# A change to a kernel

A Trainium2 kernel in raw Bass. Each change is traced through the code before it is run; then its result is given, and at the end why.

## The inputs

From the reference program:

~~~python
D_MODEL = 1024
BATCH = 1
SEQ = 256
DEPTH = 1
CHUNK = 64
D_MIX = D_MODEL
D_SSM = D_MIX // 2
SSM_GROUP = 16
N_SSM_GROUPS = D_SSM // SSM_GROUP
SSM_STATE = 64
D_ATT = D_MIX - D_SSM
HEAD_DIM = 64
N_HEADS = D_ATT // HEAD_DIM
Q_BLOCK = 128
N_EXPERTS = 64
TOP_K = 8
N_EXPERT_GROUPS = 8
TOPK_GROUPS = 4
D_EXPERT = 256
D_SHARED = 256
ROUTED_SCALE = 2.5
TOKEN_BLOCK = 128
EPS = 1e-6
DT_MIN = 1e-3
DT_MAX = 1e-1
LAMBDA_RE_MAX = -1e-4
kernel_name = "hymba_s5_stickbreak_moe_block"
_drawn_inputs = setup_inputs
def setup_inputs(seed: int = 0) -> dict:
    key = jax.random.key(seed)
    ks = jax.random.split(key, 32)
    f32 = jnp.float32
    L, G, P, H = DEPTH, N_SSM_GROUPS, SSM_STATE, SSM_GROUP
    nrm = lambda k, shape, s: jax.random.normal(k, shape, f32) * s
    gain = lambda k, shape: 1.0 + 0.01 * jax.random.normal(k, shape, f32)
    d_in = D_SSM + 3 * D_ATT
    return {
        "x": jax.random.normal(ks[0], (BATCH, SEQ, D_MODEL), f32),
        "g_mix": gain(ks[1], (L, D_MODEL)),
        "w_in": nrm(ks[2], (L, D_MODEL, d_in), D_MODEL ** -0.5),
        "lam_re": -0.5 + 0.01 * jax.random.normal(ks[3], (L, G, P), f32),
        "lam_im": jnp.pi * jnp.arange(P, dtype=f32)[None, None, :]
                  + 0.01 * jax.random.normal(ks[4], (L, G, P), f32),
        "b_re": nrm(ks[5], (L, G, P, H), (2.0 * H) ** -0.5),
        "b_im": nrm(ks[6], (L, G, P, H), (2.0 * H) ** -0.5),
        "c_re": nrm(ks[7], (L, G, H, P), (2.0 * P) ** -0.5),
        "c_im": nrm(ks[8], (L, G, H, P), (2.0 * P) ** -0.5),
        "d_skip": jax.random.normal(ks[9], (L, D_SSM), f32),
        "log_step": jax.random.uniform(ks[10], (L, G), f32, math.log(DT_MIN), math.log(DT_MAX)),
        "w_glu": nrm(ks[11], (L, D_SSM, D_SSM), D_SSM ** -0.5),
        "b_glu": nrm(ks[12], (L, D_SSM), 0.01),
        "g_q": gain(ks[13], (L, HEAD_DIM)),
        "g_k": gain(ks[14], (L, HEAD_DIM)),
        "g_out_ssm": gain(ks[15], (L, D_SSM)),
        "g_out_att": gain(ks[16], (L, D_ATT)),
        "w_out": nrm(ks[17], (L, D_MIX, D_MODEL), D_MIX ** -0.5),
        "g_ffn": gain(ks[18], (L, D_MODEL)),
        "w_router": nrm(ks[19], (L, D_MODEL, N_EXPERTS), D_MODEL ** -0.5),
        "router_bias": nrm(ks[20], (L, N_EXPERTS), 0.01),
        "e_w1": nrm(ks[21], (L, N_EXPERTS, D_MODEL, D_EXPERT), D_MODEL ** -0.5),
        "e_w3": nrm(ks[22], (L, N_EXPERTS, D_MODEL, D_EXPERT), D_MODEL ** -0.5),
        "e_w2": nrm(ks[23], (L, N_EXPERTS, D_EXPERT, D_MODEL), D_EXPERT ** -0.5),
        "s_w1": nrm(ks[24], (L, D_MODEL, D_SHARED), D_MODEL ** -0.5),
        "s_w3": nrm(ks[25], (L, D_MODEL, D_SHARED), D_MODEL ** -0.5),
        "s_w2": nrm(ks[26], (L, D_SHARED, D_MODEL), D_SHARED ** -0.5),
    }
def setup_inputs(seed=0):
    import zlib
    import numpy as np
    out = dict(_drawn_inputs(seed))
    spreads = {}
    factors = {}
    for name, (base, spread) in spreads.items():
        noise = np.random.default_rng([zlib.crc32(name.encode()), seed]).standard_normal(out[name].shape)
        drawn = base * np.exp(spread * noise) if base else spread * noise
        out[name] = __import__('jax').numpy.asarray(drawn.astype(out[name].dtype))
    for name, factor in factors.items():
        out[name] = (out[name] * factor).astype(out[name].dtype)
    return out
~~~

## The kernel

This version passes the check below. Parts that the changes do not touch are left out, as marked.

~~~python
from contextlib import ExitStack
import numpy as np
import concourse.bass as bass
from concourse import mybir
FP32 = mybir.dt.float32
BF16 = mybir.dt.bfloat16
I32 = mybir.dt.int32
ALU = mybir.AluOpType
ACT = mybir.ActivationFunctionType
AX = mybir.AxisListType
D = 1024
T = 256
DS = 512
KT = D // 128
G, P, H = 32, 64, 16
PR = G // 2
L = 8
C = T // L
NH, DH = 8, 64
# ... lines 20 to 28 stand in the diff
TWO_PI = 2 * np.pi
PI_DOWN = 3.1415925
ROUND_MAGIC = 12582912.0
RSQRT_MAGIC = 1597463007.0
def two_pi_parts():
    parts, rest = [], TWO_PI
    for bits in (10, 10, 24):
        scale = 2.0 ** (bits - 1 - np.floor(np.log2(abs(rest))))
        part = float(np.round(rest * scale) / scale)
        parts.append(float(np.float32(part)))
        rest -= parts[-1]
    return parts
def build(nc, I, out):
    ctx = ExitStack()
    with ctx:
        def sb(name, words, dt=FP32, parts=128):
            return ctx.enter_context(nc.sbuf_tensor(name, [parts, words], dt))
# ... lines 46 to 49 left out
        wreg = sb("wreg", 16384)
        acc = sb("acc", 2048)
        reg_a = sb("reg_a", 2048)
        reg_b = sb("reg_b", 2048)
        reg_c = sb("reg_c", 3072)
        reg_d = sb("reg_d", 2304)
        ident = sb("ident", 128)
        small = sb("small", 600)
        ps = [ctx.enter_context(nc.psum_tensor(f"bank{i}", [128, 512], FP32)) for i in range(8)]
        taken = {}
        def piece(region, words, size):
            at = taken.get(words, 0)
            taken[words] = at + size
            assert at + size <= region.shape[1], (words, at + size)
            return region[:, at:at + size]
# ... lines 65 to 99 left out
        hnC = reg_d[:, 0:2048].rearrange("p (k t) -> p k t", k=KT)
# ... lines 101 to 108 left out
        parts = [reg_c[:, 1024 * i:1024 * i + 1024].bitcast(BF16).rearrange("p (a k m) -> p a k m", a=2, k=KT)
# ... lines 110 to 112 left out
        sigt = reg_c[:, 0:1024].rearrange("p (m t) -> p m t", m=4)
        attE = [reg_d[:, 1152 * i:1152 * i + 384] for i in range(2)]
        attL = [reg_d[:, 1152 * i + 384:1152 * i + 768] for i in range(2)]
# ... lines 116 to 124 stand in the diff
        w_in = wreg[:, :].rearrange("p (n k c) -> p n k c", n=4, k=KT)
        w_out = wreg[:, 0:8192].rearrange("p (k n) -> p k n", k=KT)
# ... lines 127 to 134 stand in the diff
        rt = lambda n: piece(rt_region, "rt", n)
        rt_region = wreg[:, 8192:10240]
        w_rt = rt(KT * E).rearrange("p (k e) -> p k e", k=KT)
        two = lambda w: w.rearrange("p (a e) -> p a e", a=2)
        scores, biased, sel, repl, mask, gate_r = (two(rt(2 * E)) for _ in range(6))
# ... lines 140 to 145 left out
        mask_b = rt(E).bitcast(BF16).rearrange("p (a e) -> p a e", a=2)
        tri_b = rt(64).bitcast(BF16)
        ones_b = rt(64).bitcast(BF16)
        bias_bc = rt(E)
        lower = rt(64).rearrange("p (i j) -> p i j", i=NG)
        sm = lambda n: piece(small, "small", n)
        g_mix, g_ffn = sm(KT), sm(KT)
        gq, gk = sm(1), sm(1)
        g_os, g_oa, b_glu = sm(4), sm(4), sm(4)
        ones_col = sm(1)
        ssx, nm, ny, nt, nh = sm(2), sm(32), sm(32), sm(32), sm(32)
        ssqk = sm(32)
# ... lines 158 to 170 stand in the diff
        ident_ready negtri_ready iota_ready trib_ready onesb_ready lower_ready
        ones_ready ssx_ready xs_ready xT_even xT_odd xt_done spread_ready par_t_done par_evac ct_evac
        step_ready a_ready th_ready exps_ready u_done u_evac U_ready qk_done qk_evac qk_normed
        v_done v_evac gq_ready qkT_done qkT_act qkT_dve
        Et_ready Bbar_ready G_ready E_done E_act E_dve K_done K_evac diag_ready T_zero T_dma V_done S_ready
# ... lines 176 to 185 stand in the diff
        def chunked(ap):
            return ap.rearrange("p (c q a) -> p a q c", q=4, a=2)
        block = ctx.enter_context(nc.Block())
        @block.sync
        def _(sp):
# ... lines 191 to 216 left out
            sp.dma_start(g_ffn, I["g_ffn"].rearrange("o (p k) -> (o p) k", k=KT)).then_inc(S["gains_in"], 16)
# ... lines 218 to 226 left out
            for w, n in enumerate(("s_w1", "s_w3")):
                sp.dma_start(sh13[:, w], I[n].rearrange("o (p k) f -> (o p) k f", k=KT)).then_inc(S["sh_in"], 16)
            sp.dma_start(sh2, I["s_w2"].rearrange("o (p j) n -> (o p) j n", j=2)).then_inc(S["sh_in"], 16)
# ... lines 230 to 268 stand in the diff
            sp.wait_ge(S["out_done"], 64)
        @block.gpsimd
        def _(pool):
            n = [0]
            def step(ins):
                n[0] += 1
                ins.then_inc(S["pool_chain"], 1)
                pool.wait_ge(S["pool_chain"], n[0])
            step(nc.gpsimd.memset(ident[:, :], 0.0))
            nc.gpsimd.affine_select(out=ident[:, :], in_=ident[:, :], compare_op=ALU.not_equal, fill=1.0,
                                    base=0, pattern=[[-1, 128]], channel_multiplier=1).then_inc(S["ident_ready"], 1)
            nc.gpsimd.memset(Tm, 0.0).then_inc(S["T_zero"], 1)
# ... lines 281 to 287 stand in the diff
                nc.gpsimd.affine_select(out=d, in_=d, compare_op=ALU.is_gt, fill=0.0, base=0,
                                        pattern=[[0, 2], [1, 128]], channel_multiplier=-1).then_inc(S[done], 1)
# ... lines 290 to 297 left out
            step(nc.gpsimd.memset(tri_b, 1.0))
            nc.gpsimd.affine_select(out=tri_b, in_=tri_b, compare_op=ALU.is_gt, fill=0.0, base=0,
                                    pattern=[[1, 128]], channel_multiplier=-1).then_inc(S["trib_ready"], 1)
            nc.gpsimd.memset(ones_b, 1.0).then_inc(S["onesb_ready"], 1)
# ... lines 302 to 307 stand in the diff
        @block.tensor
        def _(pe):
            def mm(out_, lhsT, rhs, start=True, stop=True, **kw):
                return nc.tensor.matmul(out_, lhsT, rhs, start=start, stop=stop, **kw)
# ... lines 312 to 314 left out
            for k in range(KT):
                for a in range(2):
                    last = nc.tensor.transpose(ps[k][:, 128 * a:128 * a + 128], xsv[:, a, k, :], ident[:, :])
# ... lines 318 to 321 left out
            for n, t in enumerate((prm, prm2, prm3)):
                nc.tensor.transpose(ps[7][:, 16 * n:16 * n + 16], t[0:PR, :], ident[0:PR, 0:PR])
            nc.tensor.transpose(ps[7][0:16, 64:96], dS[0:G, :], ident[0:G, 0:G]).then_inc(S["par_t_done"], 1)
# ... lines 325 to 394 left out
            def add_logs(h):
# ... lines 396 to 399 left out
                mm(z[:, 256:384], negtri[:, :], Lm[:, 256:384], False, True, skip_group_check=True).then_inc(S["zi_done"], 1)
# ... lines 401 to 469 left out
            for a in range(2):
                for hf in range(2):
# ... lines 472 to 477 left out
                    last.then_inc(S["ops_done"], 1)
# ... lines 479 to 486 left out
            for a in range(2):
                for k in range(KT):
                    last = mm(ps[7][:, E * a:E * a + E], hn2T[:, k, 128 * a:128 * a + 128], w_rt[:, k, :], k == 0, k == KT - 1)
            last.then_inc(S["lg_done"], 1)
            pe.wait_ge(S["sh_in"], 48)
            for a in range(2):
                for k in range(KT):
                    last = mm(ps[a][:, :], hn2T[:, k, 128 * a:128 * a + 128], sh13[:, :, k, :], k == 0, k == KT - 1)
                last.then_inc(S["sh_up"], 1)
            pe.wait_ge(S["mask_ready"], 1)
            pe.wait_ge(S["trib_ready"], 1)
            pe.wait_ge(S["onesb_ready"], 1)
# ... lines 499 to 598 stand in the diff
                return nc.scalar.activation(out_, in_, ACT.Copy, scale=scale)
            act.wait_ge(S["x_in"], 64)
# ... lines 601 to 603 left out
            for k in range(1, KT, 2):
                act.wait_ge(S["xt_done"], k + 1)
                copy(hnC[:, k, :], ps[k][:, 0:256], scale=g_mix[:, k:k + 1])
                copy(chunked(hnT[:, k, :]), ps[k][:, 0:256].rearrange("p (a q c) -> p a q c", a=2, q=4),
                     scale=g_mix[:, k:k + 1]).then_inc(S["xT_odd"], 1)
            for i in range(2):
                act.wait_ge(S["par_t_done"], 2 + i)
                for half in range(2):
                    src = ps[5 + i][64 * half:64 * half + 64, :].rearrange("p (r i h) -> p r i h", r=PR, i=2)[:, :, half, :]
                    copy(Ct[i][64 * half:64 * half + 64, :, :], src).then_inc(S["ct_evac"], 1)
            uvv = uev.rearrange("p (g a h) -> p a g h", g=G, a=2)
            for a in range(2):
                act.wait_ge(S["u_done"], a + 1)
                copy(uvv[:, a], ps[a][:, :].rearrange("p (g h) -> p g h", g=G)).then_inc(S["u_evac"], 1)
# ... lines 618 to 624 left out
            nc.scalar.activation(cosv, th, ACT.Sin, scale=0.5).then_inc(S["exps_ready"], 1)
            for n in (0, 1):
                for a in range(2):
# ... lines 628 to 630 left out
                    copy(qk[:, a, 512 * n:512 * n + 512], bank[:, :]).then_inc(S["qk_evac"], 1)
            for n in range(0, 8, 2):
                act.wait_ge(S["E_done"], n + 1)
                copy(Em[:, 512 * n:512 * n + 512], ps[0][:, :]).then_inc(S["E_act"], 1)
# ... lines 635 to 639 left out
            for a in range(2):
                act.wait_ge(S["v_done"], a + 1)
                copy(v[:, a, :], ps[6 + a][:, :]).then_inc(S["v_evac"], 1)
            act.wait_ge(S["gq_ready"], 1)
            for n in (0, 1):
                act.wait_ge(S["qkT_done"], n + 1)
                copy(qT[:, 2 * n:2 * n + 2, :], ps[2 + n][:, :].rearrange("p (m t) -> p m t", m=2), scale=gq).then_inc(S["qkT_act"], 1)
# ... lines 647 to 656 left out
            def evac_pv(m):
# ... lines 658 to 660 left out
                copy(mixT[:, 4 + m, :].rearrange("p (a q c) -> p a q c", a=2, q=4), src, scale=g_oa[:, m:m + 1]).then_inc(S["pv_act"], 1)
# ... lines 662 to 673 left out
            copy(mixT[:, 0:2, :], ps[0][:, :].rearrange("p (m t) -> p m t", m=2)).then_inc(S["yT_act"], 1)
# ... lines 675 to 682 left out
            for k in range(1, KT, 2):
                act.wait_ge(S["hT_done"], k + 1)
                copy(hn2T[:, k, :], ps[k][:, 0:256], scale=g_ffn[:, k:k + 1]).then_inc(S["hT_act"], 1)
            act.wait_ge(S["lg_done"], 1)
            nc.scalar.activation(scores, ps[7][:, 0:2 * E].rearrange("p (a e) -> p a e", a=2), ACT.Sigmoid).then_inc(S["scores_ready"], 1)
            copy(parts[0], hs).then_inc(S["p1_ready"], 1)
            act.wait_ge(S["rest_ready"], 1)
            copy(parts[1], rest).then_inc(S["p2_ready"], 1)
            for a in range(2):
                act.wait_ge(S["sh_up"], a + 1)
                nc.scalar.activation(silu_o[a], ps[a][:, 0:256], ACT.Silu).then_inc(S["sh_silu"], 1)
# ... lines 694 to 734 stand in the diff
            def step(ins):
                n[0] += 1
                ins.then_inc(S["dve_chain"], 1)
                dve.wait_ge(S["dve_chain"], n[0])
            def tt(out_, a, b, op):
                return nc.vector.tensor_tensor(out_, a, b, op)
            def ts(out_, a, s1, op0, s2=None, op1=ALU.bypass):
                return nc.vector.tensor_scalar(out_, a, s1, s2, op0, op1)
            def stt(out_, a, s1, b, op0, op1):
                return nc.vector.scalar_tensor_tensor(out=out_, in0=a, scalar=s1, in1=b, op0=op0, op1=op1)
            def rsqrt_of_mean(ss, w, count):
                m, y, t = nm[:, 0:w], ny[:, 0:w], nt[:, 0:w]
                step(ts(m, ss, 1.0 / count, ALU.mult, EPS, ALU.add))
                ts(nh[:, 0:w], m, -0.5, ALU.mult)
                step(ts(y.bitcast(I32), m.bitcast(I32), -0.5, ALU.mult, RSQRT_MAGIC, ALU.add))
                for _ in range(3):
                    step(tt(t, y, y, ALU.mult))
                    step(tt(t, t, nh[:, 0:w], ALU.mult))
                    step(stt(y, t, 1.5, y, ALU.add, ALU.mult))
                return y
            def cmul(outs, x, y, tmps, done=step):
# ... lines 756 to 758 left out
                tt(tc, x[0], y[1], ALU.mult)
                step(tt(td, x[1], y[0], ALU.mult))
# ... lines 761 to 768 stand in the diff
            for a in range(2):
                ts(xs[:, a, :], acc[:, D * a:D * a + D], y[:, a:a + 1], ALU.mult).then_inc(S["xs_ready"], 1)
# ... lines 771 to 774 left out
            for k in range(0, KT, 2):
                dve.wait_ge(S["xt_done"], k + 1)
                ts(hnC[:, k, :], ps[k][:, 0:256], g_mix[:, k:k + 1], ALU.mult)
                ts(chunked(hnT[:, k, :]), ps[k][:, 0:256].rearrange("p (a q c) -> p a q c", a=2, q=4),
                   g_mix[:, k:k + 1], ALU.mult).then_inc(S["xT_even"], 1)
            dve.wait_ge(S["par_t_done"], 1)
            ts(lr, ps[7][:, 0:16], -1e-4, ALU.min)
# ... lines 782 to 787 left out
            ts(rho, mag, float(L), ALU.mult).then_inc(S["a_ready"], 1)
# ... lines 789 to 793 left out
            ts(th, th, PI_DOWN, ALU.min, -PI_DOWN, ALU.max).then_inc(S["th_ready"], 1)
# ... lines 795 to 847 left out
            products(GmV, Ct, list(range(L + 1)), -1, 0).then_inc(S["G_ready"], 1)
# ... lines 849 to 859 left out
            ts(gq, gq, float(DH) ** -0.5, ALU.mult).then_inc(S["gq_ready"], 1)
# ... lines 861 to 881 left out
            tt(Kv[:, :, 0:H], Kv[:, :, 0:H], Kdiag, ALU.add).then_inc(S["diag_ready"], 1)
# ... lines 883 to 906 left out
            tt(s3[5][:, :, 1:C], s3[6][:, :, 0:w], s3[7][:, :, 0:w], ALU.add).then_inc(S["S_ready"], 1)
            for n_ in (2, 3):
                dve.wait_ge(S["qkT_done"], n_ + 1)
                ts(kT[:, 2 * n_ - 4:2 * n_ - 2, :], ps[2 + n_][:, :].rearrange("p (m t) -> p m t", m=2), gk, ALU.mult).then_inc(S["qkT_dve"], 1)
            def clamp(h):
# ... lines 912 to 914 left out
                ts(attE[h % 2], ps[2 + h % 4][:, 0:384], 80.0, ALU.min).then_inc(S["zc_ready"], 1)
# ... lines 916 to 931 left out
            def add_projection(a, hf, bank, col):
                part = acc[:, D * a + 512 * hf:D * a + 512 * hf + 512]
                return stt(part, bank[:, :], rso[:, col + a:col + a + 1], part, ALU.mult, ALU.add)
            for a in range(2):
                for hf in range(2):
                    dve.wait_ge(S["opa_done"], 2 * a + hf + 1)
# ... lines 938 to 948 left out
            for m in range(4):
                ts(mixT[:, m, :], mixT[:, m, :], g_os[:, m:m + 1], ALU.mult).then_inc(S["ys_ready"], 1)
# ... lines 951 to 955 left out
            for a in range(2):
                for hf in range(2):
                    dve.wait_ge(S["ops_done"], 2 * a + hf + 1)
# ... lines 959 to 963 left out
            for a in range(2):
                ts(hs[:, a], acc[:, D * a:D * a + D].rearrange("p (m k) -> p k m", k=KT), y[:, a:a + 1], ALU.mult).then_inc(S["hs_ready"], 1)
            for k in range(0, KT, 2):
                dve.wait_ge(S["hT_done"], k + 1)
                ts(hn2T[:, k, :], ps[k][:, 0:256], g_ffn[:, k:k + 1], ALU.mult).then_inc(S["hT_dve"], 1)
            dve.wait_ge(S["scores_ready"], 1)
# ... lines 970 to 982 left out
            step(tt(gt_c, gt_c, eq_c, ALU.add))
            step(nc.vector.tensor_reduce(rk1, gt_c, AX.X, ALU.add))
            step(ts(gmask, rk1, float(TOPG), ALU.is_lt))
            step(ts(rk1, gmask, -1.0, ALU.add, BIG, ALU.mult))
# ... lines 987 to 989 left out
            step(tt(s4, s4, rk1.unsqueeze(3).to_broadcast([128, 2, NG, GE]), ALU.add))
# ... lines 991 to 993 left out
            step(tt(mask, repl, sel, ALU.not_equal))
            nc.vector.tensor_copy(mask_b, mask).then_inc(S["mask_ready"], 1)
            step(tt(gate_r, scores, mask, ALU.mult))
            step(nc.vector.tensor_reduce(gsum, gate_r, AX.X, ALU.add))
# ... lines 998 to 1076 stand in the diff
def kernel(**inputs):
    import numpy as _np
    import concourse.bacc as _bacc
# ... lines 1080 to 1087 left out
    out = nc.dram_tensor("out_h", (1, T, D), FP32, kind="ExternalOutput").ap()
# ... lines 1089 to 1091 left out
~~~

## The check

Each version is built for the chip and then run in the instruction-level simulator with its race detector on. The run must end, and the outputs must be finite and agree with the reference within bounds. A version can fail by a data race, a semaphore race, a deadlock, NaN or inf, wrong values, a read of memory that it has not written, or a refusal by the build. The simulator fills memory that was never written with NaN and refuses most reads of bytes that still belong to an earlier tile. The race detector takes semaphore waits and drains, with what follows from them, as order. Queue order serves between TensorE's matmuls and transposes, except in the row-tile case below; on another engine it does not order a compute instruction's write after an earlier compute instruction's read, whatever the distance. It also counts as data races, when nothing orders them, two engines on one PSUM bank and 32-partition quadrant, reads included; two matmuls from different row tiles of one tiling mode into one bank and quadrant; and two Pool instructions in which different Q7 cores both read or both write the same 16 partitions, the cores being counted from each operand's start partition. A wait on an engine's compute instruction covers its earlier compute instructions. Most reads of SBUF or PSUM bytes last written under another tensor's name are refused, padding included.

## Change 1, to the kernel above

~~~diff
--- before.py
+++ after.py
@@ -20,9 +20,13 @@
 E, TOPK, NG, GE, TOPG = 64, 8, 8, 8, 4
 F = 256
 SLOTS = 64
-EB = 8
+EB = 4
 NB = E // EB
 NPAIR = EB // 2
+MAX_EXTRA = 32
+assert MAX_EXTRA % EB == 0 and MAX_EXTRA >= T * TOPK // (SLOTS + 1)
+COLS = E + MAX_EXTRA + EB
+MAX_ITER = NB + MAX_EXTRA // EB
 EPS = 1e-6
 ROUTED_SCALE = 2.5
 BIG = 3.0e38
@@ -116,9 +120,9 @@
         attW = [reg_d[:, 1152 * i + 768:1152 * i + 1152] for i in range(2)]
         sqtmp = reg_d[:, 0:2048]
         rest = reg_d[:, 0:2048].rearrange("p (a k m) -> p a k m", a=2, k=KT)
-        Pm = reg_d[:, 0:512].bitcast(BF16).rearrange("p (a e s) -> p a e s", a=2, e=EB)
-        PG = reg_d[:, 512:1536].rearrange("p (a e s) -> p a e s", a=2, e=EB)
-        GmT = reg_a[:, 0:1024].rearrange("p (n a t) -> p n a t", n=NPAIR, a=2)
+        Pm = reg_d[:, 0:256].bitcast(BF16).rearrange("p (a e s) -> p a e s", a=2, e=EB)
+        PG = reg_d[:, 256:768].rearrange("p (a e s) -> p a e s", a=2, e=EB)
+        GmT = reg_a[:, 0:512].rearrange("p (n a t) -> p n a t", n=NPAIR, a=2)
         silu_o = [reg_b[:, 256 * i:256 * i + 256] for i in range(2)]
         act_o = [reg_b[:, 512 + 256 * i:768 + 256 * i] for i in range(2)]
         actT = [reg_b[:, 1024 + 256 * i:1280 + 256 * i].rearrange("p (j s) -> p j s", j=2) for i in range(2)]
@@ -127,8 +131,8 @@
         w_glu = wreg[:, 8192:10240].rearrange("p (k n) -> p k n", k=4)
         sh13 = wreg[:, 10240:14336].rearrange("p (w k f) -> p w k f", w=2, k=KT)
         sh2 = wreg[:, 14336:16384].rearrange("p (j n) -> p j n", j=2)
-        xTg = wreg[:, 0:4096].rearrange("p (k s) -> p k s", k=KT)
-        ysb = wreg[:, 4096:8192].rearrange("p (n d) -> p n d", n=NPAIR)
+        xTg = wreg[:, 0:2048].rearrange("p (k s) -> p k s", k=KT)
+        ysb = wreg[:, 2048:4096].rearrange("p (n d) -> p n d", n=NPAIR)
         ringV = ring[:, :].rearrange("p (s w) -> p s w", s=4)
         slot13 = [ringV[:, s, 0:4096].rearrange("p (w k f) -> p w k f", w=2, k=KT) for s in range(4)]
         slot2 = [ringV[:, s, 4096:6144].rearrange("p (j n) -> p j n", j=2) for s in range(4)]
@@ -158,13 +162,18 @@
         sso = sm(4)
         rso = sm(4)
         iota = sm(SLOTS)
-        PADE = E + EB
-        pos = sm(2 * PADE).rearrange("p (a e) -> p a e", a=2)
-        gate = sm(2 * PADE).rearrange("p (a e) -> p a e", a=2)
-        passes = small[:, taken["small"]:taken["small"] + 1].bitcast(I32)
-        taken["small"] += 1
-        mx = sm(2)
+        gate = sm(2 * COLS).rearrange("p (a e) -> p a e", a=2)
+        pos = reg_d[:, 2048:2048 + 2 * COLS].rearrange("p (a e) -> p a e", a=2)
+        n_iter = sm(1).bitcast(I32)
         gsum = sm(2)
+        rx_region = wreg[:, 4096:8192]
+        rx = lambda n: piece(rx_region, "rx", n)
+        pgT = rx(4 * 128)[0:E].rearrange("p (w a t) -> p w a t", w=2, a=2)
+        cnt, more, first, extra_its = rx(1), rx(1), rx(1), rx(1)
+        more_b = rx(1).bitcast(BF16)[:, 0:1]
+        depth, selx, offs = rx(MAX_EXTRA), rx(MAX_EXTRA), rx(MAX_EXTRA)
+        iota_x, e_col, ones_f = rx(MAX_EXTRA), rx(1), rx(128)
+        experts = rx(MAX_EXTRA).bitcast(I32)
         pos_b, gate_b = sm(2 * EB), sm(2 * EB)
         pos_b, gate_b = (w.rearrange("p (a e) -> p a e", a=2) for w in (pos_b, gate_b))
         names = """x_in gm_in params_in gains_in b_in c_in wu_in wq_in wk_in wv_in wo_in glu_in sh_in wr_in bias_in
@@ -176,10 +185,10 @@
         z_done zc_ready e_ready ln_ready sp_ready L_ready zi_done w_ready wm_ready pv_done pv_act
         y5_done y5_gelu ytok_ready yT_done yT_act yT_dve zg_done sig_ready sqs_ready ys_ready sso_done sso_evac
         opa_done ops_done h_ready ssh_ready hs_ready hT_done hT_act hT_dve p1_ready rest_ready p2_ready
-        parts_ready lg_done scores_ready mask_ready pos_done route_ready pbuilt
-        slots_chain pos_moved dve_chain pool_chain sh_up sh_silu sh_act sh_T sh_actT shd_done shared_added sh_done
+        parts_ready lg_done scores_ready mask_ready pos_done slots_ready pgT_done pgT_evac selx_ready
+        extra_done route_ready P_ready PG_ready slots_copied rx_ready cnt_done first_done dve_chain pool_chain sh_up sh_silu sh_act sh_T sh_actT shd_done acc_added
         gath_done xa xd gt_done gm_act gm_dve up_done silu_done act_ready t_done actT_ready down_done ya yd
-        comb_mm comb_done out_done""".split()
+        comb_mm out_done""".split()
         S = {n: sem(n) for n in names}
         w13_in = [sem(f"w13_in{s}") for s in range(4)]
         w2_in = [sem(f"w2_in{s}") for s in range(4)]
@@ -230,39 +239,34 @@
             w1v = I["e_w1"].rearrange("o e (p k) f -> (o e) p (k f)", k=KT)
             w3v = I["e_w3"].rearrange("o e (p k) f -> (o e) p (k f)", k=KT)
             w2v = I["e_w2"].rearrange("o e (p j) n -> (o e) p (j n)", j=2)
-            def load_pair(b, p, n=None):
-                if n is not None:
-                    sp.wait_ge(S["up_done"], n - 1)
-                for i in range(2):
-                    s = 2 * (p % 2) + i
-                    e = b * EB + (2 * p + i)
-                    sp.dma_start(ringV[:, s, 0:2048], w1v[bass.ds(e, 1)].rearrange("o p w -> (o p) w")).then_inc(w13_in[s], 16)
-                    sp.dma_start(ringV[:, s, 2048:4096], w3v[bass.ds(e, 1)].rearrange("o p w -> (o p) w")).then_inc(w13_in[s], 16)
-                if n is not None:
-                    sp.wait_ge(S["down_done"], n - 1)
-                for i in range(2):
-                    s = 2 * (p % 2) + i
-                    e = b * EB + (2 * p + i)
-                    sp.dma_start(ringV[:, s, 4096:6144], w2v[bass.ds(e, 1)].rearrange("o p w -> (o p) w")).then_inc(w2_in[s], 16)
+            def load_batch(experts_of, b=None):
+                for p in range(NPAIR):
+                    if b is not None:
+                        sp.wait_ge(S["up_done"], (b - 1) * NPAIR + (p + 1))
+                    for s in (2 * p, 2 * p + 1):
+                        e = experts_of[s]
+                        sp.dma_start(ringV[:, s, 0:2048], w1v[bass.ds(e, 1)].rearrange("o p w -> (o p) w")).then_inc(w13_in[s], 16)
+                        sp.dma_start(ringV[:, s, 2048:4096], w3v[bass.ds(e, 1)].rearrange("o p w -> (o p) w")).then_inc(w13_in[s], 16)
+                for p in range(NPAIR):
+                    if b is not None:
+                        sp.wait_ge(S["down_done"], (b - 1) * NPAIR + (p + 1))
+                    for s in (2 * p, 2 * p + 1):
+                        e = experts_of[s]
+                        sp.dma_start(ringV[:, s, 4096:6144], w2v[bass.ds(e, 1)].rearrange("o p w -> (o p) w")).then_inc(w2_in[s], 16)
             sp.wait_ge(S["y5_done"], 2)
-            load_pair(0, 0)
-            load_pair(0, 1)
+            load_batch(list(range(EB)))
             sp.wait_ge(S["zg_done"], 4)
             sp.dma_start(w_rt, I["w_router"].rearrange("o (p k) e -> (o p) k e", k=KT)).then_inc(S["wr_in"], 16)
             sp.dma_start(bias_bc, I["router_bias"].to_broadcast([128, E])).then_inc(S["bias_in"], 16)
-            with sp.Fori(0, NB - 1) as b:
-                for p, nb in ((2, b), (3, b), (0, b + 1), (1, b + 1)):
-                    load_pair(nb, p, nb * NPAIR + p)
-            for p in (2, 3):
-                load_pair(NB - 1, p, (NB - 1) * NPAIR + p)
+            with sp.Fori(1, NB) as b:
+                load_batch([b * EB + s for s in range(EB)], b)
             sp.wait_ge(S["route_ready"], 1)
-            n_pass = sp.value_load(passes[0:1, :], min_val=1, max_val=4)
-            with sp.If(n_pass > 1):
-                with sp.Fori(1, n_pass) as r:
-                    with sp.Fori(0, NB) as b:
-                        for p in range(NPAIR):
-                            load_pair(b, p, (r * NB + b) * NPAIR + p)
-            sp.wait_ge(S["comb_done"], n_pass * (NB * 4) + 1)
+            n_it = sp.value_load(n_iter[0:1, :], min_val=NB, max_val=MAX_ITER)
+            with sp.If(n_it > NB):
+                with sp.Fori(NB, n_it) as b:
+                    load_batch([sp.value_load(experts[0:1, bass.ds(b * EB - (E - s), 1)], min_val=0, max_val=E - 1)
+                                for s in range(EB)], b)
+            sp.wait_ge(S["acc_added"], n_it * 4 + 4)
             ov = out.rearrange("o (c q a) d -> q c (o a d)", q=4, a=2)
             for q in range(4):
                 sp.dma_start(ov[q], acc[32 * q:32 * q + 32, :]).then_inc(S["out_done"], 16)
@@ -281,7 +285,7 @@
             step(nc.gpsimd.memset(negtri[:, :], -1.0))
             nc.gpsimd.affine_select(out=negtri[:, :], in_=negtri[:, :], compare_op=ALU.is_ge, fill=0.0,
                                     base=0, pattern=[[-1, 128]], channel_multiplier=1).then_inc(S["negtri_ready"], 1)
-            nc.gpsimd.iota(iota, pattern=[[1, SLOTS]], base=0, channel_multiplier=0,
+            nc.gpsimd.iota(iota, pattern=[[1, SLOTS]], base=1, channel_multiplier=0,
                            allow_small_or_imprecise_dtypes=True).then_inc(S["iota_ready"], 1)
             def causal(buf, done):
                 d = buf.rearrange("p (b t) -> p b t", b=3)[:, 0::2, :]
@@ -302,6 +306,12 @@
             step(nc.gpsimd.memset(lower, 1.0))
             nc.gpsimd.affine_select(out=lower, in_=lower, compare_op=ALU.is_gt, fill=0.0, base=0,
                                     pattern=[[1, NG], [-1, NG]], channel_multiplier=0).then_inc(S["lower_ready"], 1)
+            pool.wait_ge(S["ops_done"], 4)
+            nc.gpsimd.iota(iota_x, pattern=[[1, MAX_EXTRA]], base=0, channel_multiplier=0,
+                           allow_small_or_imprecise_dtypes=True)
+            nc.gpsimd.iota(e_col, pattern=[[0, 1]], base=0, channel_multiplier=1,
+                           allow_small_or_imprecise_dtypes=True)
+            nc.gpsimd.memset(ones_f, 1.0).then_inc(S["rx_ready"], 1)
             pool.wait_ge(S["p2_ready"], 1)
             pool.wait_ge(S["rest_ready"], 1)
             nc.gpsimd.tensor_tensor(parts[2], rest, parts[1], ALU.subtract).then_inc(S["parts_ready"], 1)
@@ -499,100 +509,122 @@
             mm(ps[6][:, 0:E], tri_b, mask_b[:, 0, :])
             mm(ps[6][:, E:2 * E], tri_b, mask_b[:, 1, :], True, False)
             mm(ps[6][:, E:2 * E], ones_b, mask_b[:, 0, :], False, True)
-            mm(ps[6][:, 2 * E:3 * E], ones_b, mask_b[:, 0, :], True, False)
-            mm(ps[6][:, 2 * E:3 * E], ones_b, mask_b[:, 1, :], False, True).then_inc(S["pos_done"], 1)
+            mm(ps[6][0:E, 2 * E:2 * E + 1], mask_b[:, 0, :], ones_b[:, 0:1], True, False)
+            mm(ps[6][0:E, 2 * E:2 * E + 1], mask_b[:, 1, :], ones_b[:, 0:1], False, True).then_inc(S["pos_done"], 1)
             for a in range(2):
                 pe.wait_ge(S["sh_act"], a + 1)
                 av = act_o[a].rearrange("p (m j) -> p j m", j=2)
                 for j in range(2):
                     last = nc.tensor.transpose(ps[4 + a][:, 128 * j:128 * j + 128], av[:, j, :], ident[:, :])
                 last.then_inc(S["sh_T"], 1)
+            pe.wait_ge(S["cnt_done"], 1)
+            mm(ps[6][0:E, 2 * E + 1:2 * E + 2], tri_b[0:E, 0:E], more_b[0:E, :])
+            mm(ps[6][:, 2 * E + 2:2 * E + 3], ones_b[0:E, :], more_b[0:E, :]).then_inc(S["first_done"], 1)
+            pe.wait_ge(S["slots_ready"], 1)
+            for w, t in enumerate((pos, gate)):
+                for a in range(2):
+                    last = nc.tensor.transpose(ps[7][0:E, 256 * w + 128 * a:256 * w + 128 * a + 128], t[:, a, 0:E], ident[:, :])
+            last.then_inc(S["pgT_done"], 1)
             for a in range(2):
                 pe.wait_ge(S["sh_actT"], a + 1)
                 if a:
-                    pe.wait_ge(S["shared_added"], 2)
+                    pe.wait_ge(S["acc_added"], 2)
                 for hf in range(2):
                     for j in range(2):
                         last = mm(ps[2 + hf][:, :], actT[a][:, j, :], sh2[:, j, 512 * hf:512 * hf + 512], j == 0, j == 1)
                     last.then_inc(S["shd_done"], 1)
+            pe.wait_ge(S["selx_ready"], 1)
+            pe.wait_ge(S["pgT_evac"], 1)
+            pe.wait_ge(S["rx_ready"], 1)
+            X = MAX_EXTRA
+            for a in range(2):
+                mm(ps[6][:, X * a:X * a + X], pgT[:, 0, a, :], selx[0:E, :], True, False)
+                mm(ps[6][:, X * a:X * a + X], ones_f[0:E, :], offs[0:E, :], False, True)
+                mm(ps[6][:, X * (2 + a):X * (3 + a)], pgT[:, 1, a, :], selx[0:E, :])
+            mm(ps[6][0:1, 4 * X:5 * X], e_col[0:E, :], selx[0:E, :]).then_inc(S["extra_done"], 1)
             pe.wait_ge(S["route_ready"], 1)
+            def gather_slices(n):
+                for k in (2 * n, 2 * n + 1):
+                    o = ps[6 + n % 2][:, 256 * (k % 2):256 * (k % 2) + 256]
+                    for a in range(2):
+                        for w in range(3):
+                            last = mm(o, parts[w][:, a, k, :], Pm[:, a], a + w == 0, a + w == 3)
+                last.then_inc(S["gath_done"], 1)
             def up(it, p):
                 for i in range(2):
-                    pe.wait_ge(w13_in[2 * (p % 2) + i], (it * 2 + (p // 2 + 1)) * 32)
+                    pe.wait_ge(w13_in[2 * p + i], it * 32 + 32)
                 for k in range(KT):
                     for i in range(2):
                         e = 2 * p + i
-                        last = mm(ps[p % 2][64 * i:64 * i + 64, :], xTg[:, k, SLOTS * e:SLOTS * e + SLOTS],
-                                  slot13[2 * (p % 2) + i][:, :, k, :], k == 0, k == KT - 1)
+                        last = mm(ps[p][64 * i:64 * i + 64, :], xTg[:, k, SLOTS * e:SLOTS * e + SLOTS],
+                                  slot13[e][:, :, k, :], k == 0, k == KT - 1)
                 last.then_inc(S["up_done"], 1)
             def turn(it, p):
-                n = it * NPAIR + p
-                pe.wait_ge(S["act_ready"], n + 1)
-                av = act_o[p % 2].rearrange("p (m j) -> p j m", j=2)
+                pe.wait_ge(S["act_ready"], it * NPAIR + (p + 1))
+                av = act_o[p].rearrange("p (m j) -> p j m", j=2)
                 for j in range(2):
-                    last = nc.tensor.transpose(ps[4 + p % 2][:, 128 * j:128 * j + 128], av[:, j, :], ident[:, :])
+                    last = nc.tensor.transpose(ps[4 + p][:, 128 * j:128 * j + 128], av[:, j, :], ident[:, :])
                 last.then_inc(S["t_done"], 1)
             def down(it, p):
-                n = it * NPAIR + p
-                pe.wait_ge(S["actT_ready"], n + 1)
+                pe.wait_ge(S["actT_ready"], it * NPAIR + (p + 1))
                 for i in range(2):
-                    pe.wait_ge(w2_in[2 * (p % 2) + i], (it * 2 + (p // 2 + 1)) * 16)
+                    pe.wait_ge(w2_in[2 * p + i], it * 16 + 16)
                 if p:
-                    pe.wait_ge(S["ya"], n)
-                    pe.wait_ge(S["yd"], n)
+                    pe.wait_ge(S["ya"], it * NPAIR + p)
+                    pe.wait_ge(S["yd"], it * NPAIR + p)
                 for hf in range(2):
                     for j in range(2):
                         for i in range(2):
-                            last = mm(ps[2 + hf][64 * i:64 * i + 64, :], actT[p % 2][:, j, 64 * i:64 * i + 64],
-                                      slot2[2 * (p % 2) + i][:, j, 512 * hf:512 * hf + 512], j == 0, j == 1)
+                            last = mm(ps[2 + hf][64 * i:64 * i + 64, :], actT[p][:, j, 64 * i:64 * i + 64],
+                                      slot2[2 * p + i][:, j, 512 * hf:512 * hf + 512], j == 0, j == 1)
                 last.then_inc(S["down_done"], 1)
-            def batch(r, b):
-                it = r * NB + b
-                pe.wait_ge(S["pbuilt"], r * (NB + 1) + b + 1)
-                pe.wait_ge(S["comb_done"], it * 4 + 1)
-                for k in range(KT):
-                    if k >= 2:
-                        pe.wait_ge(S["xa" if k % 2 == 0 else "xd"], it * 4 + k // 2)
-                    for a in range(2):
-                        for n in range(3):
-                            last = mm(ps[6 + k % 2][:, :], parts[n][:, a, k, :], Pm[:, a], a + n == 0, a + n == 3)
-                    last.then_inc(S["gath_done"], 1)
+            pe.wait_ge(S["P_ready"], 1)
+            gather_slices(0)
+            gather_slices(1)
+            pe.wait_ge(S["xa"], 1)
+            gather_slices(2)
+            pe.wait_ge(S["xd"], 1)
+            gather_slices(3)
+            n_it = pe.value_load(n_iter[0:1, :], min_val=NB, max_val=MAX_ITER)
+            with pe.Fori(0, n_it) as it:
+                pe.wait_ge(S["xa"], it * 2 + 2)
+                pe.wait_ge(S["xd"], it * 2 + 2)
+                up(it, 0)
+                pe.wait_ge(S["PG_ready"], it + 1)
                 for a in range(2):
-                    pe.wait_ge(S["xa" if a == 0 else "xd"], it * 4 + 4)
                     for n in range(NPAIR):
-                        last = nc.tensor.transpose(ps[6 + a][:, 128 * n:128 * n + 128],
+                        last = nc.tensor.transpose(ps[4 + a][:, 256 + 128 * n:384 + 128 * n],
                                                    PG[:, a, 2 * n:2 * n + 2, :], ident[:, :])
                     last.then_inc(S["gt_done"], 1)
-                up(it, 0)
                 up(it, 1)
                 turn(it, 0)
-                up(it, 2)
+                pe.wait_ge(S["P_ready"], it + 2)
+                pe.wait_ge(S["acc_added"], it * 4 + 4)
+                gather_slices(0)
+                gather_slices(1)
                 down(it, 0)
                 turn(it, 1)
-                up(it, 3)
+                pe.wait_ge(S["xa"], it * 2 + 3)
+                gather_slices(2)
+                pe.wait_ge(S["xd"], it * 2 + 3)
+                gather_slices(3)
                 down(it, 1)
-                turn(it, 2)
-                turn(it, 3)
-                down(it, 2)
-                down(it, 3)
                 pe.wait_ge(S["gm_act"], it + 1)
                 pe.wait_ge(S["gm_dve"], it + 1)
-                pe.wait_ge(S["ya"], it * NPAIR + NPAIR)
-                pe.wait_ge(S["yd"], it * NPAIR + NPAIR)
-                for c in range(4):
-                    a, hf = c // 2, c % 2
-                    if c >= 2:
-                        pe.wait_ge(S["comb_done"], it * 4 + c)
+                pe.wait_ge(S["xa"], it * 2 + 4)
+                pe.wait_ge(S["xd"], it * 2 + 4)
+                for a in range(2):
                     for n in range(NPAIR):
-                        last = mm(ps[6 + c % 2][:, :], GmT[:, n, a, :], ysb[:, n, 512 * hf:512 * hf + 512], n == 0, n == NPAIR - 1)
-                    last.then_inc(S["comb_mm"], 1)
-            with pe.Fori(0, NB) as b:
-                batch(0, b)
-            n_pass = pe.value_load(passes[0:1, :], min_val=1, max_val=4)
-            with pe.If(n_pass > 1):
-                with pe.Fori(1, n_pass) as r:
-                    with pe.Fori(0, NB) as b:
-                        batch(r, b)
+                        if a == 0:
+                            pe.wait_ge(S["ya"], it * NPAIR + (n + 1))
+                            pe.wait_ge(S["yd"], it * NPAIR + (n + 1))
+                        for hf in range(2):
+                            if a == 1 and n == 0:
+                                pe.wait_ge(S["acc_added"], it * 4 + (5 + hf))
+                            last = mm(ps[6 + hf][:, :], GmT[:, n, a, :], ysb[:, n, 512 * hf:512 * hf + 512],
+                                      n == 0, n == NPAIR - 1)
+                            if n == NPAIR - 1:
+                                last.then_inc(S["comb_mm"], 1)
         @block.scalar
         def _(act):
             def copy(out_, in_, scale=1.0):
@@ -694,41 +726,38 @@
             for a in range(2):
                 act.wait_ge(S["sh_T"], a + 1)
                 copy(actT[a], ps[4 + a][:, 0:256].rearrange("p (j s) -> p j s", j=2)).then_inc(S["sh_actT"], 1)
+            def gathered(g, n):
+                act.wait_ge(S["gath_done"], g * 4 + (2 * n + 1))
+                for k in (4 * n, 4 * n + 1):
+                    last = copy(xTg[:, k, :], ps[6][:, 256 * (k % 2):256 * (k % 2) + 256], scale=g_ffn[:, k:k + 1])
+                last.then_inc(S["xa"], 1)
             def silu(it, p):
                 act.wait_ge(S["up_done"], it * NPAIR + (p + 1))
-                nc.scalar.activation(silu_o[p % 2], ps[p % 2][:, 0:256], ACT.Silu).then_inc(S["silu_done"], 1)
+                nc.scalar.activation(silu_o[p], ps[p][:, 0:256], ACT.Silu).then_inc(S["silu_done"], 1)
             def turned(it, p):
                 act.wait_ge(S["t_done"], it * NPAIR + (p + 1))
-                copy(actT[p % 2], ps[4 + p % 2][:, 0:256].rearrange("p (j s) -> p j s", j=2)).then_inc(S["actT_ready"], 1)
+                copy(actT[p], ps[4 + p][:, 0:256].rearrange("p (j s) -> p j s", j=2)).then_inc(S["actT_ready"], 1)
             def y_out(it, p):
                 act.wait_ge(S["down_done"], it * NPAIR + (p + 1))
                 copy(ysb[:, p, 0:512], ps[2][:, :]).then_inc(S["ya"], 1)
-            def batch(r, b):
-                it = r * NB + b
-                for k in range(0, KT, 2):
-                    act.wait_ge(S["gath_done"], it * KT + (k + 1))
-                    copy(xTg[:, k, :], ps[6][:, :], scale=g_ffn[:, k:k + 1]).then_inc(S["xa"], 1)
+            act.wait_ge(S["pgT_done"], 1)
+            act.wait_ge(S["ops_done"], 4)
+            copy(pgT, ps[7][0:E, :].rearrange("p (w a t) -> p w a t", w=2, a=2)).then_inc(S["pgT_evac"], 1)
+            gathered(0, 0)
+            gathered(0, 1)
+            act.wait_ge(S["route_ready"], 1)
+            n_it = act.value_load(n_iter[0:1, :], min_val=NB, max_val=MAX_ITER)
+            with act.Fori(0, n_it) as it:
+                silu(it, 0)
                 act.wait_ge(S["gt_done"], it * 2 + 1)
-                copy(GmT[:, :, 0, :], ps[6][:, :].rearrange("p (n t) -> p n t", n=NPAIR)).then_inc(S["gm_act"], 1)
-                silu(it, 0)
+                copy(GmT[:, :, 0, :], ps[4][:, 256:512].rearrange("p (n t) -> p n t", n=NPAIR)).then_inc(S["gm_act"], 1)
                 silu(it, 1)
                 turned(it, 0)
-                silu(it, 2)
+                gathered(it + 1, 0)
                 y_out(it, 0)
                 turned(it, 1)
-                silu(it, 3)
+                gathered(it + 1, 1)
                 y_out(it, 1)
-                turned(it, 2)
-                turned(it, 3)
-                y_out(it, 2)
-                y_out(it, 3)
-            with act.Fori(0, NB) as b:
-                batch(0, b)
-            n_pass = act.value_load(passes[0:1, :], min_val=1, max_val=4)
-            with act.If(n_pass > 1):
-                with act.Fori(1, n_pass) as r:
-                    with act.Fori(0, NB) as b:
-                        batch(r, b)
         @block.vector
         def _(dve):
             n = [0]
@@ -761,8 +790,6 @@
                 tt(outs[0], ta, tb, ALU.subtract)
                 done(tt(outs[1], tc, td, ALU.add))
             nc.vector.memset(negones[:, :], -1.0)
-            nc.vector.memset(pos[:, :, E:PADE], -1.0)
-            nc.vector.memset(gate[:, :, E:PADE], 0.0)
             nc.vector.memset(ones_col, 1.0).then_inc(S["ones_ready"], 1)
             dve.wait_ge(S["ssx_ready"], 2)
             y = rsqrt_of_mean(ssx, 2, D)
@@ -998,79 +1025,92 @@
             step(nc.vector.reciprocal(gsum, gsum))
             for a in range(2):
                 ts(gate[:, a, 0:E], gate_r[:, a, :], gsum[:, a:a + 1], ALU.mult, ROUTED_SCALE, ALU.mult)
+            for t in (pos, gate):
+                nc.vector.memset(t[:, :, E + MAX_EXTRA:COLS], 0.0)
             dve.wait_ge(S["pos_done"], 1)
-            step(nc.vector.reduce_max(mx[:, 0:1], ps[6][:, 2 * E:3 * E], AX.X))
-            step(stt(pos[:, :, 0:E], ps[6][:, 0:2 * E].rearrange("p (a e) -> p a e", a=2), 1.0, mask, ALU.add, ALU.mult))
-            step(ts(pos[:, :, 0:E], pos[:, :, 0:E], -1.0, ALU.add))
-            step(ts(mx[:, 1:2], mx[:, 0:1], float(SLOTS), ALU.is_gt, 1.0, ALU.add))
-            for most in (2 * SLOTS, 3 * SLOTS):
-                step(stt(mx[:, 1:2], mx[:, 0:1], float(most), mx[:, 1:2], ALU.is_gt, ALU.add))
-            nc.vector.tensor_copy(passes, mx[:, 1:2]).then_inc(S["route_ready"], 1)
+            tt_pos = stt(pos[:, :, 0:E], ps[6][:, 0:2 * E].rearrange("p (a e) -> p a e", a=2), 1.0, mask, ALU.add, ALU.mult)
+            tt_pos.then_inc(S["slots_ready"], 1)
+            dve.wait_ge(S["rx_ready"], 1)
+            step(nc.vector.tensor_copy(cnt[0:E, :], ps[6][0:E, 2 * E:2 * E + 1]))
+            step(ts(more[0:E, :], cnt[0:E, :], float(SLOTS), ALU.is_gt))
+            for most in range(2 * SLOTS, T, SLOTS):
+                step(stt(more[0:E, :], cnt[0:E, :], float(most), more[0:E, :], ALU.is_gt, ALU.add))
+            nc.vector.tensor_copy(more_b[0:E, :], more[0:E, :]).then_inc(S["cnt_done"], 1)
+            dve.wait_ge(S["first_done"], 1)
+            nc.vector.tensor_copy(first[0:E, :], ps[6][0:E, 2 * E + 1:2 * E + 2])
+            step(ts(extra_its, ps[6][:, 2 * E + 2:2 * E + 3], 1.0 / EB, ALU.mult, NB + 0.5 - 0.5 / EB, ALU.add))
+            ts(depth[0:E, :], iota_x[0:E, :], first[0:E, :], ALU.subtract)
+            step(ts(extra_its, extra_its, ROUND_MAGIC, ALU.add))
+            step(ts(extra_its, extra_its, ROUND_MAGIC, ALU.subtract))
+            nc.vector.tensor_copy(n_iter, extra_its)
+            step(ts(selx[0:E, :], depth[0:E, :], more[0:E, :], ALU.is_lt))
+            step(stt(selx[0:E, :], depth[0:E, :], 0.0, selx[0:E, :], ALU.is_ge, ALU.mult))
+            step(ts(depth[0:E, :], depth[0:E, :], -float(SLOTS), ALU.mult, -float(SLOTS), ALU.add))
+            tt(offs[0:E, :], depth[0:E, :], selx[0:E, :], ALU.mult).then_inc(S["selx_ready"], 1)
             dve.wait_ge(S["p1_ready"], 1)
             tt(rest, hs, parts[0], ALU.subtract).then_inc(S["rest_ready"], 1)
             for a in range(2):
                 dve.wait_ge(S["sh_silu"], a + 1)
                 tt(act_o[a], silu_o[a], ps[a][:, 256:512], ALU.mult).then_inc(S["sh_act"], 1)
-            def build_slots(n_built, b):
-                nc.vector.tensor_copy(pos_b, pos[:, :, bass.ds(b * EB, EB)])
-                nc.vector.tensor_copy(gate_b, gate[:, :, bass.ds(b * EB, EB)]).then_inc(S["slots_chain"], 1)
-                dve.wait_ge(S["slots_chain"], n_built * 2 + 1)
+            def place(g):
+                nc.vector.tensor_copy(gate_b, gate[:, :, bass.ds(g * EB, EB)])
+                nc.vector.tensor_copy(pos_b, pos[:, :, bass.ds(g * EB, EB)]).then_inc(S["slots_copied"], 1)
+                dve.wait_ge(S["slots_copied"], g + 1)
                 for a in range(2):
                     last = tt(Pm[:, a], iota.unsqueeze(1).to_broadcast([128, EB, SLOTS]),
                               pos_b[:, a].unsqueeze(2).to_broadcast([128, EB, SLOTS]), ALU.is_equal)
-                last.then_inc(S["slots_chain"], 1)
-                dve.wait_ge(S["slots_chain"], n_built * 2 + 2)
+                last.then_inc(S["P_ready"], 1)
+            def place_gates(g):
+                dve.wait_ge(S["P_ready"], g + 1)
                 for a in range(2):
                     last = tt(PG[:, a], Pm[:, a], gate_b[:, a].unsqueeze(2).to_broadcast([128, EB, SLOTS]), ALU.mult)
-                last.then_inc(S["pbuilt"], 1)
+                last.then_inc(S["PG_ready"], 1)
+            def gathered(g, n):
+                dve.wait_ge(S["gath_done"], g * 4 + (2 * n + 2))
+                for k in (4 * n + 2, 4 * n + 3):
+                    last = ts(xTg[:, k, :], ps[7][:, 256 * (k % 2):256 * (k % 2) + 256], g_ffn[:, k:k + 1], ALU.mult)
+                last.then_inc(S["xd"], 1)
             dve.wait_ge(S["parts_ready"], 1)
             dve.wait_ge(S["iota_ready"], 1)
-            build_slots(0, 0)
+            place(0)
+            place_gates(0)
+            dve.wait_ge(S["extra_done"], 1)
+            X = MAX_EXTRA
+            nc.vector.tensor_copy(pos[:, :, E:E + X], ps[6][:, 0:2 * X].rearrange("p (a k) -> p a k", a=2))
+            nc.vector.tensor_copy(gate[:, :, E:E + X], ps[6][:, 2 * X:4 * X].rearrange("p (a k) -> p a k", a=2))
+            nc.vector.tensor_copy(experts[0:1, :], ps[6][0:1, 4 * X:5 * X]).then_inc(S["route_ready"], 1)
             for a in range(2):
                 for hf in range(2):
                     dve.wait_ge(S["shd_done"], 2 * a + hf + 1)
                     part = acc[:, D * a + 512 * hf:D * a + 512 * hf + 512]
-                    tt(part, part, ps[2 + hf][:, :], ALU.add).then_inc(S["shared_added" if a == 0 else "sh_done"], 1)
-            dve.wait_ge(S["sh_done"], 2)
-            nc.vector.tensor_copy(mx[:, 0:1], mx[:, 1:2]).then_inc(S["comb_done"], 1)
+                    tt(part, part, ps[2 + hf][:, :], ALU.add).then_inc(S["acc_added"], 1)
+            gathered(0, 0)
+            gathered(0, 1)
             def activate(it, p):
                 dve.wait_ge(S["silu_done"], it * NPAIR + (p + 1))
-                tt(act_o[p % 2], silu_o[p % 2], ps[p % 2][:, 256:512], ALU.mult).then_inc(S["act_ready"], 1)
+                tt(act_o[p], silu_o[p], ps[p][:, 256:512], ALU.mult).then_inc(S["act_ready"], 1)
             def y_out(it, p):
                 dve.wait_ge(S["down_done"], it * NPAIR + (p + 1))
                 nc.vector.tensor_copy(ysb[:, p, 512:1024], ps[3][:, :]).then_inc(S["yd"], 1)
-            def batch(r, b):
-                it = r * NB + b
-                for k in range(1, KT, 2):
-                    dve.wait_ge(S["gath_done"], it * KT + (k + 1))
-                    ts(xTg[:, k, :], ps[7][:, :], g_ffn[:, k:k + 1], ALU.mult).then_inc(S["xd"], 1)
+            dve.wait_ge(S["route_ready"], 1)
+            n_it = dve.value_load(n_iter[0:1, :], min_val=NB, max_val=MAX_ITER)
+            with dve.Fori(0, n_it) as it:
+                dve.wait_ge(S["PG_ready"], it + 1)
+                place(it + 1)
+                activate(it, 0)
                 dve.wait_ge(S["gt_done"], it * 2 + 2)
-                nc.vector.tensor_copy(GmT[:, :, 1, :], ps[7][:, :].rearrange("p (n t) -> p n t", n=NPAIR)).then_inc(S["gm_dve"], 1)
-                activate(it, 0)
+                nc.vector.tensor_copy(GmT[:, :, 1, :], ps[5][:, 256:512].rearrange("p (n t) -> p n t", n=NPAIR)).then_inc(S["gm_dve"], 1)
+                place_gates(it + 1)
                 activate(it, 1)
-                build_slots(r * (NB + 1) + (b + 1), b + 1)
-                activate(it, 2)
+                gathered(it + 1, 0)
                 y_out(it, 0)
-                activate(it, 3)
+                gathered(it + 1, 1)
                 y_out(it, 1)
-                y_out(it, 2)
-                y_out(it, 3)
-                dve.wait_ge(S["comb_done"], it * 4 + 1)
+                dve.wait_ge(S["acc_added"], it * 4 + 4)
                 for c in range(4):
                     dve.wait_ge(S["comb_mm"], it * 4 + (c + 1))
                     part = acc[:, 512 * c:512 * c + 512]
-                    tt(part, part, ps[6 + c % 2][:, :], ALU.add).then_inc(S["comb_done"], 1)
-            with dve.Fori(0, NB) as b:
-                batch(0, b)
-            n_pass = dve.value_load(passes[0:1, :], min_val=1, max_val=4)
-            with dve.If(n_pass > 1):
-                with dve.Fori(1, n_pass) as r:
-                    dve.wait_ge(S["gt_done"], r * (NB * 2))
-                    ts(pos[:, :, 0:E], pos[:, :, 0:E], -float(SLOTS), ALU.add).then_inc(S["pos_moved"], 1)
-                    dve.wait_ge(S["pos_moved"], r)
-                    build_slots(r * (NB + 1), 0)
-                    with dve.Fori(0, NB) as b:
-                        batch(r, b)
+                    tt(part, part, ps[6 + c % 2][:, :], ALU.add).then_inc(S["acc_added"], 1)
 _INS = ["x", "g_mix", "w_in", "lam_re", "lam_im", "b_re", "b_im", "c_re", "c_im", "d_skip", "log_step", "w_glu",
         "b_glu", "g_q", "g_k", "g_out_ssm", "g_out_att", "w_out", "g_ffn", "w_router", "router_bias", "e_w1", "e_w3",
         "e_w2", "s_w1", "s_w3", "s_w2"]
~~~

### Trace

1. The hunks, in order.
 - Constants: EB 8→4, so NB=16 and NPAIR=2; MAX_EXTRA=32, COLS=100, MAX_ITER=24.
 - Views: Pm, PG and GmT shrink inside reg_d and reg_a. xTg is wreg 0:2048 and ysb is wreg 2048:4096.
 - Small pieces: gate is 200 words and n_iter replaces passes/mx. pos moves to reg_d 2048:2248, and a new rx region sits at wreg 4096:8192.
 - Semaphore names: slots_ready, pgT_done, selx_ready, extra_done, cnt_done, first_done, rx_ready and acc_added appear; comb_done and sh_done go.
 - Sync: `load_batch` loads four ring slots per iteration, with extra iterations driven by experts.
 - Pool: iota base 1; iota_x, e_col and ones_f after ops_done.
 - TensorE: count, prefix, pos/gate transposes and extra-column matmuls in banks 6 and 7, then one pipelined loop.
 - ScalarE: pgT copy and a new loop.
 - VectorE: overflow arithmetic, `place`, `place_gates` and a new loop.

2. Sizes. 2048 tokens*experts over 65 gives at most 31 extra columns, which fits 32. The last `place(it + 1)` has g ≤ 24, reading columns 96..99 of 100. Those four columns are memset to 0.0 in both pos and gate. rx uses 512+4+1+96+32+1+128+32 = 806 words of 4096. small shrinks. These close.

3. Arithmetic. tri_b keeps column > partition, so bank 6 holds an exclusive prefix. Adding 1 and multiplying by mask gives 1..cnt, or 0 when unrouted; iota runs 1..64. `more` counts thresholds 64, 128 and 192, so cnt=65 gives 1 and cnt=200 gives 3. For total extras x the iteration value is 16.375 + x/4 before rounding: x=0 gives 16, x=1 gives 17, x=4 gives 17, x=5 gives 18. offs is -64*(depth+1) where selected, so second-depth positions return to 1..64. The values are right.

4. Memory reuse. Do rx writes overtake reads of w_out (wreg 0:8192)? Pool waits `ops_done` 4, VectorE waits ops_done up to 4 in its projection loop and `rx_ready` before cnt, and ScalarE has `act.wait_ge(S["ops_done"], 4)` before pgT. Ordered. Does Pm/PG overwrite `rest` too early? `dve.wait_ge(S["parts_ready"], 1)` precedes `place(0)`. Ordered, because Pool itself waited for p2_ready.

5. Bank 6 around the count. TensorE fills columns 0:128 and 128, then increments pos_done. VectorE reads them and increments cnt_done on the more_b copy. TensorE rewrites the bank only after `pe.wait_ge(S["cnt_done"], 1)`. No two engines share the bank unordered.

6. The queues must now be read in order at this place, since each engine blocks at its own waits. VectorE after pos_done:
 - tt_pos increments slots_ready;
 - cnt and more are computed, and the more_b copy increments cnt_done;
 - `dve.wait_ge(S["first_done"], 1)`;
 - first, extra_its, depth, selx and offs, incrementing selx_ready;
 - `dve.wait_ge(S["p1_ready"], 1)`, then rest;
 - for a: wait sh_silu, then `tt(act_o[a], silu_o[a], ps[a][:, 256:512], ALU.mult).then_inc(S["sh_act"], 1)`.
 So both sh_act increments lie behind the first_done wait.

7. TensorE after pos_done:
 - for a in 0, 1: `pe.wait_ge(S["sh_act"], a + 1)`, two transposes into ps[4 + a], sh_T;
 - only then `pe.wait_ge(S["cnt_done"], 1)`, the two matmuls into bank 6, and `.then_inc(S["first_done"], 1)`.
 With values: cnt_done reaches 1, first_done is 0 and sh_act is 0. TensorE stands at sh_act ≥ 1 and VectorE stands at first_done ≥ 1.

8. Can something else release either side? first_done is a new name, so unchanged left-out lines cannot increment it; its only increment in the diff is the TensorE one. sh_act existed before, and the VectorE line above is its printed increment. A left-out sh_act increment ahead of the routing code would have to announce act_o before silu_o exists. The producer of silu_o for a=0 is the ScalarE `sh_silu` activation, which itself waits for `p1_ready` work and then `rest_ready` 1. That rest_ready comes from VectorE's `tt(rest, hs, parts[0], ALU.subtract)`, also behind first_done. So ScalarE stops at rest_ready as well, and silu_o is never made. The old version had only the pos_done wait here, with no answer from TensorE needed before sh_act. The circle is closed: TensorE → sh_act → VectorE → first_done → TensorE.

9. A second place of the same kind. Suppose step 7 were passed. TensorE in the shared down-projection has `if a: pe.wait_ge(S["acc_added"], 2)`, and only afterwards the matmuls ending in `extra_done`. VectorE runs place(0) and place_gates(0), then `dve.wait_ge(S["extra_done"], 1)`, and only afterwards the four adds that increment acc_added. acc_added is also a new name, so unchanged left-out lines cannot raise it, and its other increment, in VectorE's loop, lies behind the same wait. TensorE would hold at 0 of 2, and VectorE at 0 of 1. This is a second cycle, independent of the first.

10. Remaining places, briefly.
 - Gathers: slices 0 and 2 use bank 6 and are evacuated by ScalarE at counts 4g+1 and 4g+3; slices 1 and 3 use bank 7, VectorE at 4g+2 and 4g+4. These match.
 - Pm: `place(it + 1)` follows VectorE's wait for gath_done 4*it+4, so the old Pm is free. PG is rewritten after gt_done 2*it+2.
 - Ring: `up` waits it*32+32, and the reload waits up_done (b-1)*2+p+1, so at b=1, p=0 it needs 1.
 - Middle trip it=7: `P_ready` ≥ 9 is supplied by place(8), and `acc_added` ≥ 32 by 4 shared plus 28 from seven trips.
 - Last trip: it=n_it-1 places column group n_it and gathers it without loading weights. Sync ends on acc_added n_it*4+4, which is reached.
 - Expert index: b=16 gives s, and b=23 gives at most 31.
 None adds a fault.

11. Weighing. The earliest fault is the cycle first_done/sh_act, met on every schedule and with any inputs, since no branch surrounds it. The acc_added/extra_done cycle would come next. Up to that stop, the new reads and bank uses traced above are ordered and written. Nothing printed suggests a build refusal: the new matmuls write PSUM, the Pool additions touch SBUF only, and the [64,1] operands are plain slices. The forecast is that the run stops with TensorE, VectorE and ScalarE waiting for one another before the routed experts begin.

Verdict before the run: it deadlocks (chance of passing: 2 in 100).

### Result

The version deadlocked.

~~~text
DeadlockException: Deadlock detected!
simulate(): machine quiescent with 58 timeline(s) still parked — deadlock:
  core 0 I-1441: parked on SemWait { wait: SyncWait { sync_type: semaphore, id: 192, ant_name: Some("rest_ready"), wait_mode: sem_ge_imm, wait_value: Some(1), wait_reg: None }, receive_overhead_ns: 8 }
  core 0 I-2157: parked on SemWait { wait: SyncWait { sync_type: semaphore, id: 210, ant_name: Some("first_done"), wait_mode: sem_ge_imm, wait_value: Some(1), wait_reg: None }, receive_overhead_ns: 7 }
[cut]
~~~

## Trying a fix

Steps 7 and 8 found it: I-2157 is parked on first_done 1 (VectorE's wait) and I-1441 on rest_ready 1 (likely ScalarE's); the rest is cut. The first_done matmuls must precede TensorE's sh_act waits. Step 9's cycle goes by adding the shared output before extra_done.

~~~diff
--- before.py
+++ after.py
@@ -512,4 +512,7 @@
             mm(ps[6][0:E, 2 * E:2 * E + 1], mask_b[:, 0, :], ones_b[:, 0:1], True, False)
             mm(ps[6][0:E, 2 * E:2 * E + 1], mask_b[:, 1, :], ones_b[:, 0:1], False, True).then_inc(S["pos_done"], 1)
+            pe.wait_ge(S["cnt_done"], 1)
+            mm(ps[6][0:E, 2 * E + 1:2 * E + 2], tri_b[0:E, 0:E], more_b[0:E, :])
+            mm(ps[6][:, 2 * E + 2:2 * E + 3], ones_b[0:E, :], more_b[0:E, :]).then_inc(S["first_done"], 1)
             for a in range(2):
                 pe.wait_ge(S["sh_act"], a + 1)
@@ -518,7 +521,4 @@
                     last = nc.tensor.transpose(ps[4 + a][:, 128 * j:128 * j + 128], av[:, j, :], ident[:, :])
                 last.then_inc(S["sh_T"], 1)
-            pe.wait_ge(S["cnt_done"], 1)
-            mm(ps[6][0:E, 2 * E + 1:2 * E + 2], tri_b[0:E, 0:E], more_b[0:E, :])
-            mm(ps[6][:, 2 * E + 2:2 * E + 3], ones_b[0:E, :], more_b[0:E, :]).then_inc(S["first_done"], 1)
             pe.wait_ge(S["slots_ready"], 1)
             for w, t in enumerate((pos, gate)):
@@ -598,4 +598,5 @@
                     last.then_inc(S["gt_done"], 1)
                 up(it, 1)
+                pe.wait_ge(S["gm_act"], it + 1)
                 turn(it, 0)
                 pe.wait_ge(S["P_ready"], it + 2)
@@ -1075,4 +1076,9 @@
             place(0)
             place_gates(0)
+            for a in range(2):
+                for hf in range(2):
+                    dve.wait_ge(S["shd_done"], 2 * a + hf + 1)
+                    part = acc[:, D * a + 512 * hf:D * a + 512 * hf + 512]
+                    tt(part, part, ps[2 + hf][:, :], ALU.add).then_inc(S["acc_added"], 1)
             dve.wait_ge(S["extra_done"], 1)
             X = MAX_EXTRA
@@ -1080,9 +1086,4 @@
             nc.vector.tensor_copy(gate[:, :, E:E + X], ps[6][:, 2 * X:4 * X].rearrange("p (a k) -> p a k", a=2))
             nc.vector.tensor_copy(experts[0:1, :], ps[6][0:1, 4 * X:5 * X]).then_inc(S["route_ready"], 1)
-            for a in range(2):
-                for hf in range(2):
-                    dve.wait_ge(S["shd_done"], 2 * a + hf + 1)
-                    part = acc[:, D * a + 512 * hf:D * a + 512 * hf + 512]
-                    tt(part, part, ps[2 + hf][:, :], ALU.add).then_inc(S["acc_added"], 1)
             gathered(0, 0)
             gathered(0, 1)
~~~

TensorE now answers cnt_done before needing sh_act, and VectorE raises acc_added before needing extra_done, so both cycles open. Behind them lay a PSUM race: `turn(it, 0)` writes bank 4 while ScalarE may still copy GmT from it; the added gm_act wait, whose suppliers precede it, orders them. No count or space changes. The unexecuted loop and left-out lines keep some risk of another hidden race. Chance of passing: 77 in 100.

The patched version passed the check.

The run confirms that both cycles are gone and that nothing left behind them in the patched version fails the check; the patched version was not run on a chip. Reordering cures them, and no run tested the `gm_act` hunk alone. The try's "must precede TensorE's sh_act waits" is too strong: VectorE's `rest` and `act_o` lines above its `first_done` wait would also serve. The later `gm_act` wait is now redundant.

## Why change 1 failed

The deciding rule comes from the code: each stream stops at its own wait, and the increment it needs lies behind another stopped wait. Before the change VectorE reached `sh_act` with no answer from TensorE after `pos_done`. A chip would hang too, since the Trainium skill's page on debugging hangs lists an unsatisfiable set of semaphore waits as a cause.

The trace in hindsight. Steps 6 to 8 decided it, and the run bears them out. Step 9's second cycle holds by the code; no run reached it, and the patched version does not have it.

Step 10 is false in "None adds a fault". In the loop ScalarE reads `ps[4][:, 256:512]` into GmT after `silu(it, 0)`. `turn(it, 0)` writes `ps[4]` after `act_ready` it*2+1, which needs only that silu. No TensorE wait ahead of `turn(it, 0)` covers that read; `gm_act` is waited for only after `down(it, 1)`. That is an unordered access to one PSUM bank, which can be a collision by the Trainium skill's PSUM page; no run tested it. The patched version waits for `gm_act` first. Bank 5 was already covered: the VectorE GmT copy precedes `activate(it, 1)`, and `turn(it, 1)` waits for that. Step 8 partly reasons about left-out lines. Step 11 has the three engines "waiting for one another", which is too wide: the circle in step 8 has only TensorE and VectorE, and neither of their stopped waits is on ScalarE.

To carry over. When a change adds or moves a wait or an increment between engines in existing streams, list each engine's waits and increments in program order and look for a circle. When a transpose is moved into the spare half of a PSUM bank, check that its reader on another engine is ordered before the next write to that bank in the same quadrants, whichever columns that write takes.
